# A change to a kernel

A Trainium2 kernel in Tile. Each change is traced through the code before it is run; then its result is given, and at the end why.

## The inputs

From the reference program:

~~~python
D_MODEL = 1024
BATCH = 1
SEQ = 256
DEPTH = 2
CHUNK = 64
MEM_LEN = 256
HEAD_GROUP = 64
A_WIDTH = 384
B_WIDTH = 320
C_WIDTH = 320
MIX_WIDTH = A_WIDTH + B_WIDTH + C_WIDTH
N_MIX_GROUPS = MIX_WIDTH // HEAD_GROUP
C_GROUPS = C_WIDTH // HEAD_GROUP
A_KERNEL = 31
B_KERNEL = 3
GMLP_BLOCK = 128
PROJ_WIDTH = 2 * A_WIDTH + 3 * B_WIDTH + 2 * C_WIDTH
X_HEADS = 4
X_HEAD_DIM = D_MODEL // X_HEADS
D_FF = 2816
N_EXPERTS = 8
TOP_K = 2
D_EXPERT = 3584
N_DENSE = (DEPTH + 1) // 2
N_MOE = DEPTH // 2
EPS = 1e-6
kernel_name = "hybrid_conv_gmlp_moe_encoder"
_drawn_inputs = setup_inputs
def setup_inputs(seed: int = 0) -> dict:
    key = jax.random.key(seed)
    ks = jax.random.split(key, 32)
    f32 = jnp.float32
    def nrm(k, shape, scale):
        return jax.random.normal(k, shape, f32) * scale
    def gain(k, shape):
        return 1.0 + 0.02 * jax.random.normal(k, shape, f32)
    return {
        "x": nrm(ks[0], (BATCH, SEQ, D_MODEL), 1.0),
        "mem": nrm(ks[1], (BATCH, MEM_LEN, D_MODEL), 1.0),
        "norm_mix_g": gain(ks[2], (DEPTH, D_MODEL)),
        "w_in": nrm(ks[3], (DEPTH, D_MODEL, PROJ_WIDTH), D_MODEL ** -0.5),
        "conv_a_w": nrm(ks[4], (DEPTH, A_KERNEL, A_WIDTH), A_KERNEL ** -0.5),
        "conv_a_b": nrm(ks[5], (DEPTH, A_WIDTH), 0.02),
        "ln_a_g": gain(ks[6], (DEPTH, A_WIDTH)),
        "ln_a_b": nrm(ks[7], (DEPTH, A_WIDTH), 0.02),
        "conv_b_w": nrm(ks[8], (DEPTH, B_KERNEL, B_WIDTH), B_KERNEL ** -0.5),
        "ln_c_g": gain(ks[9], (DEPTH, C_WIDTH)),
        "ln_c_b": nrm(ks[10], (DEPTH, C_WIDTH), 0.02),
        "gmlp_ws": nrm(ks[11], (DEPTH, C_GROUPS, GMLP_BLOCK, GMLP_BLOCK), GMLP_BLOCK ** -0.5),
        "gmlp_b": 1.0 + nrm(ks[12], (DEPTH, C_GROUPS, GMLP_BLOCK), 0.1),
        "mix_out_g": gain(ks[13], (DEPTH, MIX_WIDTH)),
        "w_mix_out": nrm(ks[14], (DEPTH, MIX_WIDTH, D_MODEL), MIX_WIDTH ** -0.5),
        "norm_x_g": gain(ks[15], (DEPTH, D_MODEL)),
        "norm_mem_g": gain(ks[16], (DEPTH, D_MODEL)),
        "w_xq": nrm(ks[17], (DEPTH, D_MODEL, D_MODEL), D_MODEL ** -0.5),
        "w_xkv": nrm(ks[18], (DEPTH, D_MODEL, 2 * D_MODEL), D_MODEL ** -0.5),
        "w_xo": nrm(ks[19], (DEPTH, D_MODEL, D_MODEL), D_MODEL ** -0.5),
        "norm_ffn_g": gain(ks[20], (DEPTH, D_MODEL)),
        "ffn_w_gate": nrm(ks[21], (N_DENSE, D_MODEL, D_FF), D_MODEL ** -0.5),
        "ffn_w_up": nrm(ks[22], (N_DENSE, D_MODEL, D_FF), D_MODEL ** -0.5),
        "ffn_w_down": nrm(ks[23], (N_DENSE, D_FF, D_MODEL), D_FF ** -0.5),
        "moe_router": nrm(ks[24], (N_MOE, D_MODEL, N_EXPERTS), D_MODEL ** -0.5),
        "moe_w_gate": nrm(ks[25], (N_MOE, N_EXPERTS, D_MODEL, D_EXPERT), D_MODEL ** -0.5),
        "moe_w_up": nrm(ks[26], (N_MOE, N_EXPERTS, D_MODEL, D_EXPERT), D_MODEL ** -0.5),
        "moe_w_down": nrm(ks[27], (N_MOE, N_EXPERTS, D_EXPERT, D_MODEL), D_EXPERT ** -0.5),
        "norm_final_g": gain(ks[28], (D_MODEL,)),
    }
def setup_inputs(seed=0):
    import zlib
    import numpy as np
    out = dict(_drawn_inputs(seed))
    spreads = {}
    factors = {'ln_c_g': 3.771,
     'ln_c_b': 3.247,
     'norm_x_g': 8.0,
     'norm_mem_g': 3.846,
     'norm_final_g': 7.483,
     'norm_ffn_g': 3.169}
    for name, (base, spread) in spreads.items():
        noise = np.random.default_rng([zlib.crc32(name.encode()), seed]).standard_normal(out[name].shape)
        drawn = base * np.exp(spread * noise) if base else spread * noise
        out[name] = __import__('jax').numpy.asarray(drawn.astype(out[name].dtype))
    for name, factor in factors.items():
        out[name] = (out[name] * factor).astype(out[name].dtype)
    return out
~~~

## The kernel

This version passes the check below. Parts that the changes do not touch are left out, as marked.

~~~python
import contextlib
import numpy as np
import concourse.bass as bass
from concourse import mybir
F32 = mybir.dt.float32
F32R = mybir.dt.float32r
BF16 = mybir.dt.bfloat16
I32 = mybir.dt.int32
AF = mybir.ActivationFunctionType
OP = mybir.AluOpType
AX = mybir.AxisListType
P = 128
D = 1024
S = 256
NT = S // P
KC = D // P
AW, BW, CW = 384, 320, 320
AK, BK = 31, 3
HEADS = 4
FF = 2816
NE = 8
FE = 3584
EPS = 1e-6
RSQRT_SEED = 1597463007.0
C_MIX, C_X, C_MEM, C_FFN, C_OUT = 0, 8, 16, 24, 32
C_AW, C_AB, C_BW, C_GB = 40, 133, 136, 145
NCC = 150
KORD = [6, 7, 4, 5, 3, 0, 1, 2]
ORDER = ["6 b s k a k 6 k m g 9 k r k k t x 8 k 8 k v1000 v",
         "6 b s k a k 6 k m g 9 k r k k t 8 k v1000 v"]
TAPS = [(3, 3, 2), (3, 3, 2)]
SPL = [(j * 512, min(512, FF - j * 512)) for j in range((FF + 511) // 512)]
R_BUFS = 18
M_BUFS = 5
SPLIT_BUFS = 5
SPLIT_AHEAD = 3
SMALL_BUFS = 24
def trunk(tc, x, mem, wa, wb, wc, wl0, wk1, wl1, wff, wmoe, cc, tk, moec, ident_d, gfin, out):
    nc = tc.nc
    PE, ACT, DVE = nc.tensor, nc.scalar, nc.vector
    with contextlib.ExitStack() as c:
        c.enter_context(tc.manual_schedule())
        cp = c.enter_context(tc.tile_pool(name="cp", bufs=1))
        rp = c.enter_context(tc.tile_pool(name="rp", bufs=R_BUFS))
        mp = c.enter_context(tc.tile_pool(name="mp", bufs=M_BUFS))
        hp = c.enter_context(tc.tile_pool(name="hp", bufs=SPLIT_BUFS))
        sp = c.enter_context(tc.tile_pool(name="sp", bufs=SMALL_BUFS))
        pp = c.enter_context(tc.tile_pool(name="pp", bufs=8, space=bass.MemoryType.PSUM))
        n_ = [0]
        def nm(s):
            n_[0] += 1
            return f"{s}{n_[0]}"
        def R(shape, dt=F32, s="r"):
            return rp.tile(shape, dt, name=nm(s), tag="r")
        def M(shape, dt=F32, s="m"):
            return mp.tile(shape, dt, name=nm(s), tag="m")
        def T(shape, dt=F32):
            return sp.tile(shape, dt, name=nm("t"), tag="t")
        def mm(s="mm"):
            return pp.tile([P, 512], F32, name=nm(s), tag="mm")
        h = [cp.tile([P, D], F32, name=f"h{t}") for t in range(NT)]
        ident = cp.tile([P, P], F32, name="ident")
        cct = cp.tile([P, 2 * NCC], F32, name="cct")
        warm = sp.tile([P, 1], F32, name="warm", tag="t")
        nc.gpsimd.memset(warm, 0.0)
        def table(f):
            ACT.activation(warm, warm, f)
# ... lines 68 to 72 left out
        def col(l, i, n=1):
            return cct[:, l * NCC + i:l * NCC + i + n]
        bg = []
        def pop(n):
            while n and bg:
                q = bg.pop(0)
                q.pop(0)()
                if q:
                    bg.append(q)
                n -= 1
        class Stream:
            def __init__(self, srcs, ahead):
                self.src = srcs
                self.parts = [(i, j, w, f) for i, (_, n, w, f) in enumerate(srcs) for j in range(n)]
                self.ahead = ahead
                self.raw, self.split, self.nd, self.ns, self.i = {}, {}, 0, 0, 0
            def dma(self, upto):
                while self.nd < min(upto, len(self.src)):
                    a, n, w, _ = self.src[self.nd]
                    r = R([P, n * w], s="w")
                    if self.nd:
                        nc.sync.dma_start(out=r, in_=a)
                    else:
                        for j in range(n):
                            nc.sync.dma_start(out=r[:, j * w:(j + 1) * w], in_=a[:, j * w:(j + 1) * w])
                    self.raw[self.nd] = r
                    self.nd += 1
            def do_split(self):
# ... lines 101 to 108 left out
                hi = hp.tile([P, w], F32R, name=nm("hi"), tag="hi")
                lo = hp.tile([P, w], F32R, name=nm("lo"), tag="lo")
# ... lines 111 to 114 left out
                self.dma(c + self.ahead)
            def get(self, held=0):
                i = self.i
                while self.ns < min(i + 1 + SPLIT_AHEAD, i - held + SPLIT_BUFS, len(self.parts)):
                    self.do_split()
                self.i += 1
                return self.split.pop(i)
            def many(self, n):
                return [self.get(held=j) for j in range(n)]
        def mm3(ps, ah, al, bh, bl, start, stop):
            PE.matmul(ps, ah, bh, start=start, stop=False)
            PE.matmul(ps, ah, bl, start=False, stop=False)
            PE.matmul(ps, al, bh, start=False, stop=stop)
        def tok(t):
            return slice(t * P, (t + 1) * P)
        def rsqrt(v, n):
# ... lines 131 to 146 left out
        class Rms:
            def __init__(self, src):
                self.src = src
                self.ss = T([P, NT, 2])
            def sq(self, t, n):
                src = self.src[t][:, n * 512:(n + 1) * 512]
                ACT.activation(M([P, 512], BF16, s="jk"), src, AF.Square, accum_out=self.ss[:, t, n:n + 1])
            def r(self):
                v = T([P, NT])
                DVE.tensor_tensor(v, self.ss[:, :, 0], self.ss[:, :, 1], op=OP.add)
                DVE.tensor_scalar(v, v, 1.0 / D, EPS, op0=OP.mult, op1=OP.add)
                return rsqrt(v, NT)
            def all(self):
                for t in range(NT):
                    for n in range(2):
                        self.sq(t, n)
                return self.r()
        def evict_hl(hi, lo, ps):
            ACT.activation(hi, ps, AF.Copy)
            DVE.tensor_tensor(lo, ps, hi.bitcast(F32), op=OP.subtract)
        def evict_bank(items):
            for hi, lo, ps, g in items:
                ACT.activation(hi, ps, AF.Copy, scale=g)
            for hi, lo, ps, g in items:
                DVE.scalar_tensor_tensor(lo, ps, g, hi.bitcast(F32), op0=OP.mult, op1=OP.subtract)
        class XT:
            def __init__(self, s="xt"):
                self.t = [R([P, 2, 4, S], F32R, s=s) for _ in range(2)]
            def hi(self, k, sl=slice(None)):
                return self.t[k // 4][:, 0, k % 4, sl]
            def lo(self, k, sl=slice(None)):
                return self.t[k // 4][:, 1, k % 4, sl]
        def transpose_in(xt, xs, l, gcol, ks):
            for k0 in range(0, len(ks), 2):
                kk = ks[k0:k0 + 2]
                ps = mm().rearrange("p (k s) -> p k s", k=2)
                for j, k in enumerate(kk):
                    for t in range(NT):
                        PE.transpose(ps[:, j, tok(t)], xs[:, t, k * P:(k + 1) * P], ident)
                evict_bank([(xt.hi(k), xt.lo(k), ps[:, j, :], col(l, gcol + k)) for j, k in enumerate(kk)])
        class Norm:
            def __init__(self, l, gcol, split=True):
                self.l, self.g, self.split = l, gcol, split
                self.xt = XT() if split else None
                self.xf = None if split else R([P, KC, S], s="xf")
                self.rms = Rms(h)
            def T(self, t, k0s=(0, 4)):
                for k0 in k0s:
                    ps = mm()
                    for j in range(4):
                        k = k0 + j
                        PE.transpose(ps[:, j * P:(j + 1) * P], h[t][:, k * P:(k + 1) * P], ident)
                    src = [(k0 + j, ps[:, j * P:(j + 1) * P], col(self.l, self.g + k0 + j)) for j in range(4)]
                    if self.split:
                        evict_bank([(self.xt.hi(k, tok(t)), self.xt.lo(k, tok(t)), p_, g) for k, p_, g in src])
                    else:
                        for k, p_, g in src:
                            if k0:
                                ev = lambda k=k, p_=p_, g=g: DVE.tensor_scalar(
                                    self.xf[:, k, tok(t)], p_, g, None, op0=OP.mult)
                                if t:
                                    bg.append([ev])
                                else:
                                    ev()
                            else:
                                ACT.activation(self.xf[:, k, tok(t)], p_, AF.Copy, scale=g)
            def stats(self):
                self.rms.sq(1, 1)
                self.r = self.rms.r()
        def proj_cm(st, xt, ps):
            wh, wl = st.get()
            for k in range(KC):
                w = slice(k * P, (k + 1) * P)
                mm3(ps, wh[:, w], wl[:, w], xt.hi(k), xt.lo(k), k == 0, k == KC - 1)
        def residual(accs, t, n):
            w = slice(n * 512, (n + 1) * 512)
            DVE.tensor_tensor(h[t][:, w], accs[t][n], h[t][:, w], op=OP.add)
        def out_parts(parts, ks, accs, src, first, last, nxt):
            for t in range(NT):
                for n in range(2):
# ... lines 227 to 237 left out
        def banks():
            return [[mm("acc") for _ in range(2)] for _ in range(NT)]
        def project_out(st, order, src, nxt, hook):
            accs = banks()
            for i, k in enumerate(order[:-3]):
                hook(i)
                out_parts([st.get()], [k], accs, src, i == 0, False, None)
            hook(KC - 3)
            out_parts(st.many(3), order[-3:], accs, src, False, True, nxt)
        class KV:
            def __init__(self, l):
                self.l = l
                self.k = [None, None]
                self.v = [None, None]
                self.nk = 0
                self.nv = 0
            def load(self):
                self.m = R([P, NT, D], s="mem")
                nc.sync.dma_start(out=self.m, in_=mem.rearrange("(t p) d -> p t d", p=P))
            def rows(self):
                return [self.m[:, t, :] for t in range(NT)]
            def stats(self):
                self.r = Rms(self.rows()).all()
            def scale(self):
                for t, m in enumerate(self.rows()):
                    ACT.activation(m, m, AF.Copy, scale=self.r[:, t:t + 1])
            def prep(self):
                self.mt = R([P, KC, S], s="mt")
                for b in range(KC // 2):
                    ps = mm().rearrange("p (k s) -> p k s", k=2)
                    for j in range(2):
                        for t in range(NT):
                            k = 2 * b + j
                            PE.transpose(ps[:, j, tok(t)], self.m[:, t, k * P:(k + 1) * P], ident)
                    for j in range(2):
                        k = 2 * b + j
                        ACT.activation(self.mt[:, k, :], ps[:, j, :], AF.Copy, scale=col(self.l, C_MEM + k))
# ... lines 275 to 289 left out
            def split_m(self, halves=(0, 1)):
                if halves[0] == 0:
                    self.ms = XT("ms")
                for i in halves:
                    t = self.ms.t[i]
                    src = self.mt[:, 4 * i:4 * i + 4, :]
                    ACT.activation(t[:, 0], src, AF.Copy)
                    DVE.tensor_tensor(t[:, 1], src, t[:, 0].bitcast(F32), op=OP.subtract)
# ... lines 298 to 314 left out
            def kh(self, hd, d, i):
                return self.k[hd // 2][:, i, hd % 2, d, :]
            def vh(self, hd, m, d, i):
                return self.v[hd // 2][:, i, hd % 2, m, d * P:(d + 1) * P]
# ... lines 319 to 333 left out
        def mixer(l, st, kv, norm, start):
# ... lines 335 to 339 left out
            def load_tk():
                nc.sync.dma_start(out=tkt, in_=tk[l])
                nc.gpsimd.memset(wst[64:128, :, 0:64], 0.0)
# ... lines 343 to 348 left out
            nc.gpsimd.memset(ga[:, :, 0:pa], 0.0)
            nc.gpsimd.memset(gb[:, :, 0:pb], 0.0)
            start()
            def rr(t):
                return norm.r[:, t:t + 1]
            def tap(dst, src, k, n, wc, bc=None):
                w = col(l, wc + k)[0:n]
                if k:
                    return lambda: DVE.scalar_tensor_tensor(dst, src[:, k:k + S], w, dst, op0=OP.mult, op1=OP.add)
                if bc is None:
                    return lambda: ACT.activation(dst, src[:, 0:S], AF.Copy, scale=w)
                return lambda: ACT.activation(dst, src[:, 0:S], AF.Identity, scale=w, bias=col(l, bc)[0:n])
            def a_block(i, hooks):
                z = token_group(st, xt, 1, 2 * P, 4, TAPS[l][0], hooks)
                g = M([P, NT, P], s="g")
                sg = M([P, NT, P], s="sg")
                for t in range(NT):
                    ACT.activation(sg[:, t, :], z[t][0][:, P:], AF.Sigmoid, scale=rr(t))
                for t in range(NT):
                    DVE.scalar_tensor_tensor(g[:, t, :], z[t][0][:, 0:P], rr(t), sg[:, t, :],
                                             op0=OP.mult, op1=OP.mult)
                def channels():
                    ps = mm()
                    for t in range(NT):
                        PE.transpose(ps[:, tok(t)], g[:, t, :], ident)
                    ACT.activation(ga[:, i, pa:], ps[:, 0:S], AF.Copy)
                    bg.append([tap(ca[:, i, :], ga[:, i, :], k, P, C_AW + i * AK, C_AB + i) for k in range(AK)])
                return channels
            todo = []
            for i in range(3):
                if todo:
                    hook = {0: todo.pop()}
                else:
                    hook = {}
                if i == 1:
                    hook[1] = load_tk
                todo.append(a_block(i, hook))
            hook = {0: todo.pop()}
            if l == 0:
                hook.update({2: kv.stats, 4: kv.scale})
            zb = token_group(st, xt, 3, BW, 1, TAPS[l][1], hook)
            y = R([P, NT, D], s="y")
            pr = []
            for t in range(NT):
                cg, p_, b_ = M([P, BW], s="cg"), M([P, BW], s="pr"), y[:, t, AW:AW + BW]
                ACT.activation(cg, zb[t][1], AF.Copy, scale=rr(t))
                DVE.scalar_tensor_tensor(p_, zb[t][2], rr(t), cg, op0=OP.mult, op1=OP.mult)
                ACT.activation(b_, zb[t][0], AF.Copy, scale=rr(t))
                pr.append(p_)
            def b_channels():
                for i, n in enumerate((P, P, 64)):
                    ps = mm()
                    for t in range(NT):
                        PE.transpose(ps[0:n, tok(t)], pr[t][:, i * P:i * P + n], ident)
                    ACT.activation(gb[0:n, i, pb:], ps[0:n, 0:S], AF.Copy)
                    bg.insert(0, [tap(cb[0:n, i, :], gb[0:n, i, :], k, n, C_BW + i * BK) for k in range(BK)])
            zc = token_group(st, xt, 2, CW, 1, TAPS[l][2], {1: b_channels, 4: kv.prep} if l == 0 else {1: b_channels})
            cv = []
            for t in range(NT):
                v, u = M([P, CW], s="cv"), y[:, t, AW + BW:]
                ACT.activation(v, zc[t][1], AF.Gelu_apprx_tanh, scale=rr(t))
                ACT.activation(u, zc[t][0], AF.Gelu_apprx_tanh, scale=rr(t))
                cv.append(v)
            table(AF.Silu)
            def ln(dst, src, g, b, on_dve):
                def stats():
                    mv = T([P, NT, 2])
                    for t in range(NT):
                        bs = T([P, 6])
                        DVE.bn_stats(bs, src[t])
                        DVE.bn_aggr(mv[:, t, :], bs)
                    v = T([P, NT])
# ... lines 421 to 424 left out
                    for t in range(NT):
                        if t < on_dve:
                            DVE.tensor_scalar(dst[t], src[t], mv[:, t, 0:1], r[:, t:t + 1],
                                              op0=OP.subtract, op1=OP.mult)
                        else:
                            ACT.activation(dst[t], src[t], AF.Identity, scale=r[:, t:t + 1], bias=nb[:, t:t + 1])
                def affine(t):
                    DVE.tensor_tensor(dst[t], dst[t], g, op=OP.mult)
                    DVE.tensor_tensor(dst[t], dst[t], b, op=OP.add)
                return stats, affine
            def group_rms(c0, n, on_act):
# ... lines 436 to 438 left out
                def squares(g0=0, g1=ng):
                    for t in range(NT):
                        q = M([P, (g1 - g0) * 64], s="sq")
                        sq.append(q)
                        if on_act:
                            for g in range(g0, g1):
                                w = slice((g - g0) * 64, (g - g0 + 1) * 64)
                                ACT.activation(q[:, w], y[:, t, c0 + g * 64:c0 + (g + 1) * 64], AF.Square,
                                               accum_out=ss[:, t * ng + g:t * ng + g + 1])
                        else:
                            ACT.activation(q, y[:, t, c0:c0 + n], AF.Square)
                def scale():
                    if not on_act:
                        for t in range(NT):
                            DVE.tensor_reduce(ss[:, t * ng:(t + 1) * ng], sq[t].rearrange("p (g c) -> p g c", c=64),
                                              axis=AX.X, op=OP.add)
                    v = T([P, NT * ng])
                    DVE.tensor_scalar(v, ss, 1.0 / 64, EPS, op0=OP.mult, op1=OP.add)
                    r = rsqrt(v, NT * ng)
                    for t in range(NT):
                        yv = y[:, t, c0:c0 + n].rearrange("p (g c) -> p g c", c=64)
                        DVE.tensor_tensor(yv, yv, r[:, t * ng:(t + 1) * ng].unsqueeze(2).to_broadcast([P, ng, 64]),
                                          op=OP.mult)
                return squares, scale
            sq_bc, sc_bc = group_rms(AW, BW + CW, True)
            sq_a, sc_a = group_rms(0, AW, False)
            def b_back():
                for t in range(NT):
                    ps = mm()
                    for i, n in enumerate((P, P, 64)):
                        PE.transpose(ps[:, i * P:i * P + n], cb[0:n, i, tok(t)], ident[0:n, 0:n])
                    b = y[:, t, AW:AW + BW]
                    DVE.tensor_tensor(b, ps[:, 0:BW], b, op=OP.mult)
                sq_bc(0, 5)
            cm = []
            def c_mix():
                for t in range(NT):
                    ps = mm()
                    for g in range(5):
                        w = slice(g * 64, (g + 1) * 64)
                        PE.matmul(ps[:, w], wst[:, g, :], cv[t][:, w], start=True, stop=True)
                    m = M([P, CW], s="mx")
                    for g in range(5):
                        w = slice(g * 64, (g + 1) * 64)
                        ACT.activation(m[:, w], ps[:, w], AF.Identity, bias=col(l, C_GB + g))
                    cm.append(m)
            def c_gate():
                for t in range(NT):
                    u = y[:, t, AW + BW:]
                    DVE.tensor_tensor(u, cm[t], u, op=OP.mult)
                sq_bc(5, 10)
            yt = XT()
            st_c, af_c = ln(cv, cv, lncg, lncb, 0)
            def affine_c():
                for t in range(NT):
                    af_c(t)
# ... lines 495 to 497 left out
            for w in ORDER[l].split():
                if w.isdigit():
                    pop(int(w))
                elif w[0] == "v":
                    kv.v_head(st, (lambda: pop(int(w[1:]))) if w[1:] else None)
                else:
                    acts[w]()
            pop(1000)
            aps = []
            for t in range(NT):
                ps = mm()
                for i in range(3):
                    PE.transpose(ps[:, i * P:(i + 1) * P], ca[:, i, tok(t)], ident)
                aps.append(ps[:, 0:AW])
            ya = [y[:, t, 0:AW] for t in range(NT)]
            st_a, af_a = ln(ya, aps, lnag, lnab, 1)
# ... lines 514 to 521 left out
            def hook(i):
                if i == 1:
                    sc_a()
                if i == 4:
                    transpose_in(yt, y, l, C_OUT, KORD[5:8])
            project_out(st, KORD, lambda k, t: (yt.hi(k, tok(t)), yt.lo(k, tok(t))), nxt, hook)
            return nxt
        def attention(l, st, kv, norm, nxt):
# ... lines 530 to 536 left out
            def qproj(hd):
                ps = mm().rearrange("p (d s) -> p d s", d=2)
                for d in range(2):
                    proj_cm(st, xt, ps[:, d, :])
                q[hd] = [M([P, 2, S], F32R, s="q") for _ in range(2)]
                evict_hl(q[hd][0], q[hd][1], ps)
            def scores(hd):
                ps = mm().rearrange("p (t s) -> p t s", t=2)
                qh, ql = q.pop(hd)
                for t in range(NT):
                    for d in range(2):
                        mm3(ps[:, t, :], qh[:, d, tok(t)], ql[:, d, tok(t)],
                            kv.kh(hd, d, 0), kv.kh(hd, d, 1), d == 0, d == 1)
                mx = T([P, NT])
# ... lines 551 to 555 left out
                for t in range(NT):
                    ACT.activation(e[:, t, :], ps[:, t, :], AF.Exp, bias=nb[:, t:t + 1], scale=r16[:, t:t + 1],
                                   accum_out=sm[:, t:t + 1])
                rs = T([P, NT])
# ... lines 560 to 563 left out
            def p_transpose(hd):
                ps = mm().rearrange("p (m s) -> p m s", m=2)
                e = p.pop(hd)
                for m in range(NT):
                    for t in range(NT):
                        PE.transpose(ps[:, m, tok(t)], e[:, t, m * P:(m + 1) * P], ident)
                pt[hd] = [M([P, NT, S], F32R, s="pt") for _ in range(2)]
                evict_hl(pt[hd][0], pt[hd][1], ps)
            def values(hd):
                ps = mm().rearrange("p (d s) -> p d s", d=2)
                ph, pl = pt.pop(hd)
                for d in range(2):
                    for m in range(NT):
                        mm3(ps[:, d, :], kv.vh(hd, m, d, 0), kv.vh(hd, m, d, 1),
                            ph[:, m, :], pl[:, m, :], m == 0, m == NT - 1)
                if hd % 2 == 0:
                    o[hd // 2] = R([P, 2, 2, 2, S], F32R, s="o")
                t = o[hd // 2]
                evict_hl(t[:, 0, hd % 2], t[:, 1, hd % 2], ps)
            def osrc(k, t):
                hd, d = k // 2, k % 2
                return tuple(o[hd // 2][:, i, hd % 2, d, tok(t)] for i in range(2))
            qproj(0)
            qproj(1)
# ... lines 588 to 597 left out
            def hook(i):
                if i == 2:
                    p_transpose(2)
                    p_transpose(3)
                if i == 3:
                    values(2)
                if i == 4:
                    values(3)
            project_out(st, list(range(KC)), osrc, nxt, hook)
        later = []
        def pe_later(n=1):
            for _ in range(n):
                if later:
                    later.pop(0)()
        class Step:
            ahead = before = mid = r = nxt = half = done = None
        def up(st, s, accs, mid=None):
            np_ = s.w // 128
            per = 1024 // s.w
            def part(i, wh, wl, t):
                for j in range(per):
                    k = i * per + j
                    w = slice(j * s.w, (j + 1) * s.w)
                    a, b = s.x(k, t)
                    mm3(accs[t][:, 0:s.w], a, b, wh[:, w], wl[:, w], k == 0, k == KC - 1)
            if mid and s.nt > 1:
                parts = st.many(np_)
                for t in range(s.nt):
                    for i in range(np_):
                        part(i, *parts[i], t)
                        if t == 0 and i == np_ // 2 - 1:
                            mid()
            else:
                for i in range(np_):
                    w = st.get()
                    for t in range(s.nt):
                        part(i, *w, t)
                    if mid and i == 1:
                        mid()
        def act_T(s):
# ... lines 638 to 640 left out
            for t in range(s.nt):
                ps = mm()
                for f in range(s.w // P):
                    PE.transpose(ps[:, f * P:(f + 1) * P], s.a[t][:, f * P:(f + 1) * P], ident)
                if s.nt > 1:
                    ah, al = both[:, t, 0], both[:, t, 1]
                else:
                    ah, al = M([P, 512], F32R, s="ah"), M([P, 512], F32R, s="al")
                evict_hl(ah[:, 0:s.w], al[:, 0:s.w], ps[:, 0:s.w])
                s.ah.append(ah)
                s.al.append(al)
        def down(st, s, hook=None):
            nf = s.w // P
            if s.first:
                s.box["acc"] = [[mm("acc") for _ in range(2)] for _ in range(s.nt)]
            accs = s.box["acc"]
            def src(f, t):
                fs = slice(f * P, (f + 1) * P)
                return s.ah[t][:, fs], s.al[t][:, fs]
            if s.nxt:
                out_parts(st.many(nf), list(range(nf)), accs, src, False, True, s.nxt)
                return
            def part(f, t, n, wh, wl):
                w = slice(n * 512, (n + 1) * 512)
                mm3(accs[t][n], *src(f, t), wh[:, w], wl[:, w], s.first and f == 0, s.last and f == nf - 1)
            for f in range(nf):
                w = st.get()
                for t in range(s.nt):
                    for n in range(2):
                        part(f, t, n, *w)
                        if s.half and f == nf - 1:
                            s.half(n, accs[t][n])
                if f == nf // 2 - 1 and hook:
                    hook()
            if s.done:
                s.done()
        def swiglu(st, steps):
            prev = None
            for s in steps:
                if s.before:
                    s.before()
                if s.ahead:
                    st.ahead = s.ahead
                g = [mm() for _ in range(s.nt)]
                up(st, s, g, s.mid)
                s.a = []
                for t in range(s.nt):
                    a = M([P, 512], s="a")
                    ACT.activation(a[:, 0:s.w], g[t][:, 0:s.w], AF.Silu, scale=s.r(t) if s.r else 1.0)
                    s.a.append(a)
                pe_later()
                if prev:
                    act_T(prev)
                pe_later()
                u = [mm() for _ in range(s.nt)]
                up(st, s, u)
                for t in range(s.nt):
                    a, b = s.a[t][:, 0:s.w], u[t][:, 0:s.w]
                    if s.r:
                        DVE.scalar_tensor_tensor(a, b, s.r(t), a, op0=OP.mult, op1=OP.mult)
                    else:
                        DVE.tensor_tensor(a, b, a, op=OP.mult)
                pe_later()
                if prev:
                    down(st, prev, None if s is not steps[-1] else lambda: act_T(s))
                pe_later()
                prev = s
            down(st, prev)
            pe_later(1000)
        def dense_ffn(st, norm, nxt, before):
            box = {}
            steps = []
            def first_mid():
                norm.T(1)
                table(AF.Silu)
                norm.stats()
            for i, (c0, w) in enumerate(SPL):
                s = Step()
                s.w, s.nt, s.box = w, NT, box
                s.x = lambda k, t: (norm.xt.hi(k, tok(t)), norm.xt.lo(k, tok(t)))
                s.r = lambda t: norm.r[:, t:t + 1]
                s.first, s.last = i == 0, i == len(SPL) - 1
                if i == 0:
                    s.mid = first_mid
                s.before = before.get(i)
                if s.last:
                    s.nxt = nxt
                steps.append(s)
            swiglu(st, steps)
        mct = cp.tile([P, 256], F32, name="mct")
        iota = mct[:, 128:256]
        tri = cp.tile([P, 2, P], BF16, name="tri")
        def load_moe():
            f = M([P, P], s="tri")
            nc.sync.dma_start(out=mct, in_=moec[:, 0:256])
            nc.sync.dma_start(out=f, in_=moec[:, 256:384])
            nc.gpsimd.tensor_copy(tri[:, 0, :], f)
            nc.gpsimd.memset(tri[:, 1, :], 1.0)
        def route(norm):
            rt = mct[:, 0:64].rearrange("p (k e) -> p k e", e=NE)
            earlier = mct[:, 64:128].rearrange("p (e f) -> p e f", f=NE)
            ps = mm()
            lp = ps[:, 0:NT * NE].rearrange("p (t e) -> p t e", t=NT)
            def logits(t, ks):
                for k in ks:
                    PE.matmul(lp[:, t, :], norm.xf[:, k, tok(t)], rt[:, k, :], start=k == 0, stop=k == KC - 1)
            norm.rms.sq(1, 1)
            norm.T(1, (0,))
            logits(0, range(4))
            norm.T(1, (4,))
            r = norm.rms.r()
            pop(1000)
            logits(0, range(4, KC))
            logits(1, range(KC))
            xn = R([P, NT, D], s="xn")
            for t in range(NT):
                ACT.activation(xn[:, t, :], h[t], AF.Copy, scale=r[:, t:t + 1])
            lg, rank = T([P, NT, NE]), T([P, NT, NE])
            DVE.tensor_copy(lg, lp)
            a, b = M([P, NT, NE, NE], s="rk"), M([P, NT, NE, NE], s="rk")
            other = lg.unsqueeze(2).to_broadcast([P, NT, NE, NE])
            mine = lg.unsqueeze(3).to_broadcast([P, NT, NE, NE])
            DVE.tensor_tensor(a, other, mine, op=OP.is_gt)
            DVE.tensor_tensor(b, other, mine, op=OP.is_equal)
            DVE.tensor_tensor(b, b, earlier.unsqueeze(1).to_broadcast([P, NT, NE, NE]), op=OP.mult)
            DVE.tensor_tensor(a, a, b, op=OP.add)
            DVE.tensor_reduce(rank, a, axis=AX.X, op=OP.add)
            one, two, sel = T([P, NT, NE]), T([P, NT, NE]), T([P, NT, NE])
            selb = T([P, NT, NE], BF16)
            DVE.tensor_scalar(selb, rank, 1.5, None, op0=OP.is_lt)
            DVE.tensor_scalar(sel, rank, 1.5, None, op0=OP.is_lt)
            pc = mm()
            pos = pc[:, 0:NT * NE].rearrange("p (t e) -> p t e", t=NT)
            cnt = pc[:, 32:32 + NE]
            PE.matmul(pos[:, 0, :], tri[:, 0, :], selb[:, 0, :], start=True, stop=True)
            PE.matmul(pos[:, 1, :], tri[:, 1, :], selb[:, 0, :], start=True, stop=False)
            PE.matmul(pos[:, 1, :], tri[:, 0, :], selb[:, 1, :], start=False, stop=True)
            PE.matmul(cnt, tri[:, 1, :], selb[:, 0, :], start=True, stop=False)
            PE.matmul(cnt, tri[:, 1, :], selb[:, 1, :], start=False, stop=True)
            slot = cp.tile([P, NT, NE], F32, name="slot")
            DVE.scalar_tensor_tensor(slot, pos, 1.0, sel, op0=OP.add, op1=OP.mult)
            comb = cp.tile([P, NT, NE], F32, name="comb")
            nmax = cp.tile([P, 1], I32, name="nmax")
            def weights():
                mxc = T([P, 1])
                DVE.tensor_reduce(mxc, cnt, axis=AX.X, op=OP.max)
                DVE.tensor_copy(nmax, mxc)
                DVE.tensor_scalar(one, rank, 0.5, None, op0=OP.is_lt)
                for t in range(NT):
                    DVE.tensor_scalar(lg[:, t, :], lg[:, t, :], r[:, t:t + 1], None, op0=OP.mult)
                DVE.tensor_tensor(two, sel, one, op=OP.subtract)
                m1, m2 = T([P, NT]), T([P, NT])
                a, b = T([P, NT, NE]), T([P, NT, NE])
                DVE.tensor_tensor(a, one, lg, op=OP.mult)
                DVE.tensor_tensor(b, two, lg, op=OP.mult)
                DVE.tensor_reduce(m1, a, axis=AX.X, op=OP.add)
                DVE.tensor_reduce(m2, b, axis=AX.X, op=OP.add)
                dm, ex, w1, w2 = T([P, NT]), T([P, NT]), T([P, NT]), T([P, NT])
                DVE.tensor_tensor(dm, m2, m1, op=OP.subtract)
                ACT.activation(ex, dm, AF.Exp)
                DVE.tensor_scalar(w1, ex, 1.0, None, op0=OP.add)
                DVE.reciprocal(w1, w1)
                DVE.tensor_tensor(w2, w1, ex, op=OP.mult)
                for t in range(NT):
                    DVE.tensor_scalar(one[:, t, :], one[:, t, :], w1[:, t:t + 1], None, op0=OP.mult)
                    DVE.scalar_tensor_tensor(comb[:, t, :], two[:, t, :], w2[:, t:t + 1], one[:, t, :],
                                             op0=OP.mult, op1=OP.add)
            return (slot, comb, nmax, xn), weights
        class Final:
            def load(self):
                self.x, self.g = R([P, NT, D], s="fin"), R([P, D], s="gf")
                nc.sync.dma_start(out=self.g, in_=gfin)
                self.rms = Rms(h)
            def half(self, t, n):
                w = slice(n * 512, (n + 1) * 512)
                self.rms.sq(t, n)
                nc.gpsimd.tensor_tensor(self.x[:, t, w], h[t][:, w], self.g[:, w], op=OP.mult)
            def write(self):
                r = self.rms.r()
                for n in range(2):
                    w = slice(n * 512, (n + 1) * 512)
                    DVE.tensor_scalar(self.x[:, 0, w], self.x[:, 0, w], r[:, 0:1], None, op0=OP.mult)
                    ACT.activation(self.x[:, 1, w], self.x[:, 1, w], AF.Copy, scale=r[:, 1:2])
                    for t in range(NT):
                        nc.sync.dma_start(out=out[t * P:(t + 1) * P, w], in_=self.x[:, t, w])
        def moe_pass(l, st, routed, base, presplit=0, mid=None):
            slot, comb, nmax, xn = routed
            if base:
                here = T([P, NT, NE])
                DVE.tensor_scalar(here, slot, -float(base), None, op0=OP.add)
                slot = here
            xg, scat = {}, {}
            fin = Final()
            def gather(e):
                box = {}
                def one_hot():
                    pg = M([P, NT, P], s="pg")
                    for t in range(NT):
                        DVE.tensor_scalar(pg[:, t, :], iota, slot[:, t, e:e + 1], None,
                                          op0=OP.is_equal)
                    box["pg"] = pg
                    xg[e] = R([P, 2, KC, P], F32R, s="xg")
                def block(k0):
                    ps = mm()
                    for j in range(4):
                        kk = slice((k0 + j) * P, (k0 + j + 1) * P)
                        for t in range(NT):
                            PE.matmul(ps[:, j * P:(j + 1) * P], xn[:, t, kk], box["pg"][:, t, :],
                                      start=t == 0, stop=t == NT - 1)
                    evict_bank([(xg[e][:, 0, k0 + j], xg[e][:, 1, k0 + j], ps[:, j * P:(j + 1) * P],
                                 col(l, C_FFN + k0 + j)) for j in range(4)])
                def back():
                    ps = mm()
                    for t in range(NT):
                        PE.transpose(ps[:, tok(t)], box["pg"][:, t, :], ident)
                    scat[e] = M([P, S], F32R, s="sc")
                    ACT.activation(scat[e], ps[:, 0:S], AF.Copy)
                return [one_hot, lambda: block(0), lambda: block(4), back]
            def finish(e):
                y = []
                def half(n, acc):
                    if not n:
                        y.append(R([P, 2, D], F32R, s="y"))
                    w = slice(n * 512, (n + 1) * 512)
                    evict_hl(y[0][:, 0, w], y[0][:, 1, w], acc)
                def part(t, n):
                    ps = mm()
                    w = slice(n * 512, (n + 1) * 512)
                    sc = scat[e][:, tok(t)]
                    PE.matmul(ps, sc, y[0][:, 0, w], start=True, stop=False)
                    PE.matmul(ps, sc, y[0][:, 1, w], start=False, stop=True)
                    DVE.scalar_tensor_tensor(h[t][:, w], ps, comb[:, t, e:e + 1], h[t][:, w],
                                             op0=OP.mult, op1=OP.add)
                    if e == NE - 1:
                        fin.half(t, n)
                def done():
                    if e < NE - 1:
                        later.append(lambda: None)
                    for n in range(2):
                        for t in range(NT):
                            later.append(lambda t=t, n=n: part(t, n))
                    if e == NE - 1:
                        later.append(fin.write)
                return half, done
            for i, f in enumerate(gather(0)):
                f()
                if i == 0:
                    for _ in range(presplit):
                        st.do_split()
            steps = []
            nj = FE // 512
            for e in range(NE):
                box = {}
                for j in range(nj):
                    s = Step()
                    s.w, s.nt, s.box = 512, 1, box
                    s.x = lambda k, t, e=e: (xg[e][:, 0, k], xg[e][:, 1, k])
                    s.first, s.last = j == 0, j == nj - 1
                    if s.last:
                        s.half, s.done = finish(e)
                    if s.last and e == NE - 1:
                        s.before = fin.load
                    if j == 3 and e + 1 < NE:
                        s.before = lambda e=e + 1: later.extend(gather(e))
                    if e == 0 and j == 0:
                        s.mid = mid
                    if e == 0:
                        s.ahead = {2: R_BUFS - 3, 5: R_BUFS - 4}.get(j)
                    steps.append(s)
            swiglu(st, steps)
        def seq(a, n, w, full=False):
            return [(a[i], n, w, full) for i in range(a.shape[0])]
        def group(l):
            return seq(wa[l], 2, 1024) + seq(wb[l], 2, 3 * BW) + seq(wc[l], 2, 2 * CW)
        def rest(a):
            n = a.shape[0] - 16
            return seq(a[0:n], 2, 1024, True) + seq(a[n:], 2, 1024)
        st = Stream(group(0) + rest(wl0) + seq(wff, 2, 1024) + seq(wk1[0:1], 1, 1024, True) + group(1)
                    + seq(wk1[1:2], 1, 1024, True) + rest(wl1) + seq(wmoe, 2, 1024), 3)
        st.dma(3)
        kv = KV(0)
        kv.load()
        norm = Norm(0, C_MIX)
        def start0():
            norm.T(0)
            st.do_split()
            norm.T(1)
            st.do_split()
            norm.r = norm.rms.all()
        norm = mixer(0, st, kv, norm, start0)
        nxt = Norm(0, C_FFN)
        attention(0, st, kv, norm, nxt)
        st.ahead = 6
        kv1 = KV(1)
        norm, nxt = nxt, Norm(1, C_MIX)
        dense_ffn(st, norm, nxt, {1: kv1.load, 2: kv1.stats, 3: kv1.scale, 4: kv1.prep, 5: kv1.split_m})
        st.ahead = 3
        load_moe()
        norm = nxt
        def start1():
            kv1.k_block(st)
            table(AF.Sigmoid)
            norm.T(1)
            norm.stats()
        norm = mixer(1, st, kv1, norm, start1)
        nxt = Norm(1, C_FFN, split=False)
        attention(1, st, kv1, norm, nxt)
        st.ahead = R_BUFS - 2
        routed, weights = route(nxt)
        moe_pass(1, st, routed, 0, 3, weights)
        nv = nc.values_load(routed[2][0:1, 0:1], min_val=0, max_val=S)
        with tc.If(nv > P):
            moe_pass(1, Stream(seq(wmoe, 2, 1024), 5), routed, P)
def _halves(blocks):
    a = np.stack(blocks)
    n = a.shape[0]
    return np.ascontiguousarray(a.reshape(n // 2, 2, P, 1024).transpose(0, 2, 1, 3).reshape(n // 2, P, 2048))
def _cm(w, cols):
    return w[:, cols].reshape(KC, P, P).transpose(1, 0, 2).reshape(P, 1024)
def _groups(a):
    w = a["w_in"]
    ga = np.stack([_halves([
        np.concatenate([w[l][:, o + i * P:o + (i + 1) * P] for o in (0, AW)], 1)
        .reshape(2, 4, P, 2 * P)[g].transpose(1, 0, 2).reshape(P, 1024)
        for i in range(3) for g in range(2)]) for l in range(2)])
    out = [ga]
    for c0, n in ((2 * AW, 3 * BW), (2 * AW + 3 * BW, 2 * CW)):
        v = w[:, :, c0:c0 + n]
        out.append(np.ascontiguousarray(
            v.reshape(2, KC // 2, 2, P, n).transpose(0, 1, 3, 2, 4).reshape(2, KC // 2, P, 2 * n)))
    return out
def _dense(l, a):
    def r(o, n):
        return list(range(o, o + n))
    wkv = a["w_xkv"][l]
    kb = [_cm(wkv, r(i * P, P)) for i in range(KC)]
    vb = []
    for hd in range(HEADS):
        v = wkv[:, D + hd * 256:D + (hd + 1) * 256].reshape(2, 4, P, 256)
        vb += [v[i].transpose(1, 0, 2).reshape(P, 1024) for i in range(2)]
    wm = a["w_mix_out"][l]
    mo = [wm[k * P:(k + 1) * P] for k in KORD]
    q = [_cm(a["w_xq"][l], r(i * P, P)) for i in range(KC)]
    xo = [a["w_xo"][l][k * P:(k + 1) * P] for k in range(KC)]
    rest = vb[0:6] + mo + vb[6:8] + q + xo
    if l == 0:
        return _halves(kb + rest)
    return np.stack(kb[0:2]), _halves(kb[2:8] + rest)
def _ffn_blocks(wg, wu, wd, spl):
    def up(w, c0, n):
        per = 1024 // n
        b = w[:, c0:c0 + n].reshape(KC // per, per, P, n)
        return [b[i].transpose(1, 0, 2).reshape(P, 1024) for i in range(KC // per)]
    def dn(c0, n):
        return [wd[c0 + f * P:c0 + (f + 1) * P] for f in range(n // P)]
    return [(up(wg, c0, n), up(wu, c0, n), dn(c0, n)) for c0, n in spl]
def _pipeline(steps):
    blocks = []
    prev = None
    for g, u, d in steps:
        blocks += g + u
        if prev is not None:
            blocks += prev
        prev = d
    return blocks + prev
def _layout(a):
# ... lines 1007 to 1014 left out
    steps = []
    for e in range(NE):
        steps += _ffn_blocks(a["moe_w_gate"][0, e], a["moe_w_up"][0, e], a["moe_w_down"][0, e],
                             [(j * 512, 512) for j in range(FE // 512)])
# ... lines 1019 to 1021 left out
    for l in range(2):
# ... lines 1023 to 1025 left out
        for i in range(3):
            cc[l, :, C_AW + i * AK:C_AW + (i + 1) * AK] = a["conv_a_w"][l][:, i * P:(i + 1) * P].T
            cc[l, :, C_AB + i] = a["conv_a_b"][l][i * P:(i + 1) * P]
            n = P if i < 2 else 64
            cc[l, 0:n, C_BW + i * BK:C_BW + (i + 1) * BK] = a["conv_b_w"][l][:, i * P:i * P + n].T
        cc[l, :, C_GB:C_GB + 5] = a["gmlp_b"][l].T
# ... lines 1032 to 1039 left out
    mc = np.zeros((P, 384), np.float32)
    mc[:, 0:64] = a["moe_router"][0].reshape(KC, P, NE).transpose(1, 0, 2).reshape(P, 64)
    mc[:, 64:128] = np.tril(np.ones((NE, NE), np.float32), -1).reshape(1, 64)
    mc[:, 128:256] = np.arange(1, P + 1, dtype=np.float32)[None]
    mc[:, 256:384] = np.triu(np.ones((P, P), np.float32), 1)
    f["moec"] = mc
    f["ident"] = np.eye(P, dtype=np.float32)
    f["gfin"] = np.ascontiguousarray(np.broadcast_to(a["norm_final_g"][None], (P, D)))
    return f
_INS = ["x", "mem", "wa", "wb", "wc", "wl0", "wk1", "wl1", "wff", "wmoe", "cc", "tk", "moec", "ident", "gfin"]
_OUTS = [((S, D), "float32")]
def kernel(**inputs):
# ... lines 1052 to 1057 left out
    for name in _INS:
        a = np.ascontiguousarray(laid[name])
        arrays[f"in_{name}_dram"] = a
        args.append(nc.dram_tensor(f"in_{name}_dram", a.shape, mybir.dt.from_np(a.dtype), kind="ExternalInput").ap())
    for i, (shape, dtype) in enumerate(_OUTS):
        dt = mybir.dt.from_np(np.dtype(dtype))
        args.append(nc.dram_tensor(f"out_{i}_dram", shape, dt, kind="ExternalOutput").ap())
# ... lines 1065 to 1069 left out
~~~

## The check

Each version is built for the chip and then run in the instruction-level simulator with its race detector on. The run must end, and the outputs must be finite and agree with the reference within bounds. A version can fail by a data race, a semaphore race, a deadlock, NaN or inf, wrong values, a read of memory that it has not written, or a refusal by the build. The simulator fills memory that was never written with NaN and refuses most reads of bytes that still belong to an earlier tile. Tile gives a tile its slot at its first write; tiles of one tag take their slots in the order in which the code first writes them, while other ready work may be reordered; a deadlock over slots is found when the kernel is built. The race detector takes semaphore waits and drains, with what follows from them, as order. Queue order serves between TensorE's matmuls and transposes, except in the row-tile case below; on another engine it does not order a compute instruction's write after an earlier compute instruction's read, whatever the distance. It also counts as data races, when nothing orders them, two engines on one PSUM bank and 32-partition quadrant, reads included; two matmuls from different row tiles of one tiling mode into one bank and quadrant; and two Pool instructions in which different Q7 cores both read or both write the same 16 partitions, the cores being counted from each operand's start partition. A wait on an engine's compute instruction covers its earlier compute instructions. Most reads of SBUF or PSUM bytes last written under another tensor's name are refused, padding included.

## Change 1, to the kernel above

~~~diff
--- before.py
+++ after.py
@@ -752,9 +752,6 @@
             pop(1000)
             logits(0, range(4, KC))
             logits(1, range(KC))
-            xn = R([P, NT, D], s="xn")
-            for t in range(NT):
-                ACT.activation(xn[:, t, :], h[t], AF.Copy, scale=r[:, t:t + 1])
             lg, rank = T([P, NT, NE]), T([P, NT, NE])
             DVE.tensor_copy(lg, lp)
             a, b = M([P, NT, NE, NE], s="rk"), M([P, NT, NE, NE], s="rk")
@@ -805,7 +802,7 @@
                     DVE.tensor_scalar(one[:, t, :], one[:, t, :], w1[:, t:t + 1], None, op0=OP.mult)
                     DVE.scalar_tensor_tensor(comb[:, t, :], two[:, t, :], w2[:, t:t + 1], one[:, t, :],
                                              op0=OP.mult, op1=OP.add)
-            return (slot, comb, nmax, xn), weights
+            return (slot, comb, nmax, r, []), weights
         class Final:
             def load(self):
                 self.x, self.g = R([P, NT, D], s="fin"), R([P, D], s="gf")
@@ -824,20 +821,26 @@
                     for t in range(NT):
                         nc.sync.dma_start(out=out[t * P:(t + 1) * P, w], in_=self.x[:, t, w])
         def moe_pass(l, st, routed, base, presplit=0, mid=None):
-            slot, comb, nmax, xn = routed
+            slot, comb, nmax, r, saved = routed
             if base:
                 here = T([P, NT, NE])
                 DVE.tensor_scalar(here, slot, -float(base), None, op0=OP.add)
                 slot = here
             xg, scat = {}, {}
             fin = Final()
+            def save():
+                saved.append(R([P, NT, D], s="hs"))
+                for t in range(NT):
+                    ACT.activation(saved[0][:, t, :], h[t], AF.Copy)
             def gather(e):
                 box = {}
                 def one_hot():
-                    pg = M([P, NT, P], s="pg")
-                    for t in range(NT):
-                        DVE.tensor_scalar(pg[:, t, :], iota, slot[:, t, e:e + 1], None,
-                                          op0=OP.is_equal)
+                    pg = M([P, 2, NT, P], s="pg")
+                    for t in range(NT):
+                        DVE.tensor_scalar(pg[:, 0, t, :], iota, slot[:, t, e:e + 1], r[:, t:t + 1],
+                                          op0=OP.is_equal, op1=OP.mult)
+                    for t in range(NT):
+                        DVE.tensor_scalar(pg[:, 1, t, :], iota, slot[:, t, e:e + 1], None, op0=OP.is_equal)
                     box["pg"] = pg
                     xg[e] = R([P, 2, KC, P], F32R, s="xg")
                 def block(k0):
@@ -845,14 +848,15 @@
                     for j in range(4):
                         kk = slice((k0 + j) * P, (k0 + j + 1) * P)
                         for t in range(NT):
-                            PE.matmul(ps[:, j * P:(j + 1) * P], xn[:, t, kk], box["pg"][:, t, :],
+                            src = saved[0][:, t, kk] if saved else h[t][:, kk]
+                            PE.matmul(ps[:, j * P:(j + 1) * P], src, box["pg"][:, 0, t, :],
                                       start=t == 0, stop=t == NT - 1)
                     evict_bank([(xg[e][:, 0, k0 + j], xg[e][:, 1, k0 + j], ps[:, j * P:(j + 1) * P],
                                  col(l, C_FFN + k0 + j)) for j in range(4)])
                 def back():
                     ps = mm()
                     for t in range(NT):
-                        PE.transpose(ps[:, tok(t)], box["pg"][:, t, :], ident)
+                        PE.transpose(ps[:, tok(t)], box["pg"][:, 1, t, :], ident)
                     scat[e] = M([P, S], F32R, s="sc")
                     ACT.activation(scat[e], ps[:, 0:S], AF.Copy)
                 return [one_hot, lambda: block(0), lambda: block(4), back]
@@ -882,7 +886,9 @@
                     if e == NE - 1:
                         later.append(fin.write)
                 return half, done
-            for i, f in enumerate(gather(0)):
+            first = gather(0)
+            later.append(first.pop())
+            for i, f in enumerate(first):
                 f()
                 if i == 0:
                     for _ in range(presplit):
@@ -900,12 +906,13 @@
                         s.half, s.done = finish(e)
                     if s.last and e == NE - 1:
                         s.before = fin.load
-                    if j == 3 and e + 1 < NE:
+                    if j == nj - 1 and e + 1 < NE:
                         s.before = lambda e=e + 1: later.extend(gather(e))
                     if e == 0 and j == 0:
                         s.mid = mid
-                    if e == 0:
-                        s.ahead = {2: R_BUFS - 3, 5: R_BUFS - 4}.get(j)
+                    if (e, j) == (1, 0) and not base:
+                        s.before = save
+                    s.ahead = {(0,5):R_BUFS-2,(0,6):R_BUFS-4}.get((e, j))
                     steps.append(s)
             swiglu(st, steps)
         def seq(a, n, w, full=False):
@@ -945,7 +952,7 @@
         norm = mixer(1, st, kv1, norm, start1)
         nxt = Norm(1, C_FFN, split=False)
         attention(1, st, kv1, norm, nxt)
-        st.ahead = R_BUFS - 2
+        st.ahead = R_BUFS - 1
         routed, weights = route(nxt)
         moe_pass(1, st, routed, 0, 3, weights)
         nv = nc.values_load(routed[2][0:1, 0:1], min_val=0, max_val=S)
~~~

### Trace

1. The diff, hunk by hunk.
- `route`: removes `xn` (tag "r", 8 KiB per partition) and its two ACT copies. It now returns `(slot, comb, nmax, r, [])`.
- `moe_pass` head: unpacks `r, saved`. New `save()` writes an R tile "hs" [P, NT, D] from `h` on ACT.
- `one_hot`: `pg` becomes [P, 2, NT, P]. Plane 0 is one-hot times `r`, plane 1 is the plain one-hot.
- `block`: the stationary operand is `h[t][:, kk]`, or `saved[0]` once it exists. The moving operand is plane 0.
- `back`: transposes plane 1.
- Start of pass: expert 0's `back` goes into `later`.
- Steps: gather(e+1) moves from j == 3 to j == 6; `save` runs before step (1,0) in the first pass only; `ahead` becomes 16 at (0,5) and 14 at (0,6).
- `trunk`: `st.ahead` goes from 16 to 17.

2. Removal of `xn`. Its readers were `block` and the conditional second pass. The only printed unpacking, `slot, comb, nmax, r, saved = routed`, matches the new tuple, and `routed[2]` is still `nmax`. No other read of `xn` remains.

3. The new operand `r`. It comes from `r = norm.rms.r()`, before `one_hot`. It already served as a [P, 1] scalar in `weights`: `lg[:, t, :], r[:, t:t + 1]`. Two pointer scalars in one VectorE instruction must share a dtype, as the Trainium skill says. `slot` is a cp F32 tile and `here` is F32 by `T`'s default. The body of `rsqrt` is partly left out, but `ln` already pairs F32 `mv` with an `r` of that kind as two scalars (its `r` line is also left out). Here `r` also scaled F32 data directly, and like that one it carries F32 values. Legal.

4. Does holding `r` for the whole MoE exhaust tag "t" (24 slots)? In `weights`, `r` is now live beside at most `lg, rank, one, two, sel, selb, mxc, m1, m2, a, b, dm, ex, w1, w2`, about 16. Afterwards those die and only a few T tiles (`here`, Final's) join `r`. Slots come from a free pool: the earlier `xn` was held while dozens of R tiles turned over, so a long-lived tile does not block a rotation. No shortage.

5. `pg` size: 2·2·128·4 = 2048 bytes. Tag "m" already holds 2048-byte tiles (`M([P, 512])` F32), so the slot size does not grow.

6. Values. Old: xn = h·r, gathered by 0/1, then scaled by the gain. New: the sum over tokens of h·(onehot·r), then the same gain. `iota` runs from 1, so unselected slots of 0 (or negative after the base shift) match nothing, and 0·r = 0. Each output has at most one nonzero product. The operands are F32 on both sides, as the router's logits are. `back` uses plane 1, so the scatter is not scaled by `r`. The results agree up to rounding.

7. Order of `later` at the start. The loop runs `one_hot`, three `do_split`s, block(0) and block(4); `back` waits in `later`. Step (0,0): up g with `weights` at i == 1, then `a`, then the first `pe_later` pops `back`, writing scat[0]. Its first reader is `part` of expert 0, queued by `done` in step (1,0). Written in time. M live there: pg, a00, scat0.

8. Step (0,6): `before` queues four functions. Is `later` otherwise empty? Yes, since (0,0) took the only one. `pe_later` is called four times in a step with `prev`: after `a`, after act_T, after up u, after down. So `one_hot`, block(0), block(4) and `back` all run inside (0,6). xg[1] is complete before step (1,0) reads it. For e ≥ 1: the `None` goes at (e,0), the four parts at (e,1), so `later` is again empty at (e,6). Last gather: e = 6 queues gather(7) at (6,6). At (7,6), `before` stays `fin.load`, since e + 1 < NE is false.

9. Does a gather read an already updated `h`? gather(0) and gather(1) are written out with `saved` empty and read `h`. `h` is first updated by `part` of expert 0. In step (1,0), `down(prev)` calls `done`, and the last `pe_later` pops the `None`. The first `part` is therefore in (1,1). `save` runs at the beginning of (1,0), before any update. gather(2) at (1,6) finds `saved[0]`. Tile's write-after-read tracking on `h` covers PE and ACT reads against the DVE write. The second pass finds `saved` filled and the original `h`, and `not base` avoids a second save.

10. M slots at (0,6), five in all. On writing a06: scat0, a05, ah04, al04, a06. `pg` takes ah04's or al04's slot after down of (0,4), which is earlier in PE order. act_T(05): ah takes the other, al takes a05's after the transposes. Live: scat0, a06, pg, ah, al = 5. scat1 comes after down(05), which frees ah and al. Step (1,0): scat0, scat1, a10, ah, al with a06 freed by its transposes = 5. The old order reached the same five with scat1 made at (0,3). No cycle.

11. R slots, 18. `do_split` is partly left out; `self.dma(c + self.ahead)` keeps about `ahead` raw tiles. Old start: 16 + xn + xg0 = 18. New: 17 + xg0 = 18, with xf's slot passing to xg0 after the logits, which need no MoE raw. Through (0,4) nothing else is added.
- (0,5): 16. At (0,6), xg1 gives 16 + xg0 + xg1 = 18 even if no raw had been consumed; two chunks have been, so about 16 in all.
- (1,0): 14 + xg0 + xg1 + hs = 17, then y = 18, while xg0 is free anyway after up u of (0,6).
- Middle trip, (4,0): 14 + hs + xg4 + y = 17, plus a dying xg3 = 18.
- (7,6): about 8 chunks remain, plus hs, xg7, y, x, gf = 13.

12. Second pass. It begins with ahead 5 and hs held. At (0,5) ahead becomes 16: 16 + hs + xg0 = 18. At (0,6) ahead drops to 14 before the splits, and xg1 is written after four more parts (two chunks) are split: 14 + hs + xg0 + xg1 = 17, or 18 with one chunk unfinished. Those splits precede the eviction in the code and depend only on earlier work. The old second pass reached 15 + xn + xg0 + xg1 = 18. y at (1,0): 14 + hs + xg1 + y = 17. It fits.

13. PSUM: the gather at j = 6 meets two accumulators, g or u, a block bank and an act_T bank, as it did at j = 3. `pc` lives until `weights`, and expert 0's `back` comes after that. In a bank the four column groups run one after another, each closed before the next `start`. Accesses by ACT and DVE follow through `evict_bank`, which is unchanged.

14. Neighbours of `save`: two ACT copies to disjoint halves of hs, reading `h`, which the last residual finished long before. Every byte of hs (t = 0, 1) is written under that name before gather(2) reads it. The two added `one_hot` writes fill plane 1, so no plane of `pg` is read unwritten.

15. Weighing. No fault survived. The riskiest new access is the reading of `h` in gather(1); the four pops in step (0,6), with expert 0's first `part` only in (1,1), close it. The R count reaches exactly 18 in places, as the passing version did, and rests on `do_split`, partly unseen. The forecast is a pass.

Verdict before the run: it passes the check (chance of passing: 86 in 100).

### Result

The version passed the check.

## Why change 1 passed

A near version deadlocked:

~~~text
DeadlockException: Deadlock detected!
Tile xg3247_15339 (needed by I-15358, InstActivation from kernel.py::169) is waiting for a slot of tag 'r' of pool 'rp' (bufs=18); all of that tag's slots are held by hs1171_6835, w3193_15132, w3194_15134, w3195_15136, w3196_15138, w3197_15140, w3198_15142, w3199_15144, w3200_15146, w3203_15158, w3208_15180, w3218_15214, w3223_15236, w3228_15259, w3233_15281, w3239_15304, w3244_15326, xg3108_14812.
If the tiles on a line above must be live at the same time, raise bufs= for their tag or give some of them another tag.
  line 1074, in kernel: with _tile.TileContext(nc) as tc:
~~~

From that version to this one (the hunks that bear on the fault; 3 others are left out):

~~~diff
--- before.py
+++ after.py
@@ -908,12 +907,11 @@
                     if s.last and e == NE - 1:
                         s.before = fin.load
-                    if j == 3 and e + 1 < NE:
+                    if j == nj - 1 and e + 1 < NE:
                         s.before = lambda e=e + 1: later.extend(gather(e))
                     if e == 0 and j == 0:
                         s.mid = mid
-                    if e == 0:
-                        s.ahead = {2: R_BUFS - 2, 4: R_BUFS - 3, 5: R_BUFS - 4}.get(j)
-                        if j == 5 and not base:
-                            s.before = save
+                    if (e, j) == (1, 0) and not base:
+                        s.before = save
+                    s.ahead = {(0,5):R_BUFS-2,(0,6):R_BUFS-4}.get((e, j))
                     steps.append(s)
             swiglu(st, steps)
~~~

The narrowest place is tag "r" (18 slots) in the second pass, where `saved` is already filled and `hs` stays held. The near version sets `st.ahead` to `R_BUFS - 2` = 16 at j == 2 and queues gather(1) at j == 3. Its message lists `hs1171_6835`, sixteen `w` tiles and `xg3108_14812`: 18 slots held while `xg3247_15339` asks for a nineteenth. The message does not name the pass. Second pass, expert 0, is the likely reading: in the first pass `save` comes at j == 5, when ahead drops to 14, after gather(1).

In this version `if j == nj - 1 and e + 1 < NE:` puts gather(1) at (0,6), and `{(0,5):R_BUFS-2,(0,6):R_BUFS-4}` lowers ahead to 14 there. At (0,5) the count is 16 + hs + xg0 = 18. Up g of (0,6) then takes four parts, two chunks, before `one_hot`, so xg1 makes 14 + hs + xg0 + xg1 = 17. The first pass starts at 17 + xg0 = 18.

The rule is the 18-slot limit of `R_BUFS` with deadlock found at build, from the code and the message.

On a chip. No chip run of this version is shown, and a pass in the simulator leaves that open.

The trace in hindsight. The forecast was right. Step 12 decided it, with step 11: its second-pass sums, 16 + hs + xg0 = 18 and then 17 with xg1, are the ones the near version broke at 19. Steps 11 and 12 rest on `do_split`, partly left out; step 3 leans on left-out lines of `rsqrt` and `ln`. The pass settles the doubt about a chunk still unfinished at xg1's write, and the M count of five in step 10. Step 15 ranked the read of `h` in gather(1) as riskiest, though the slot count was the tighter place.

To carry over. When a change keeps a tile live into a second pass over the same code, add up the tag's slots again for that pass, at the step where prefetch depth is highest and the next buffer is first written.
